# A change to a kernel

A Trainium2 kernel in raw Bass. Each change is traced through the code before it is run; then its result is given, and at the end why.

## The inputs

From the reference program:

~~~python
D_MODEL = 1024
BATCH = 1
SEQ = 1024
DEPTH = 1
MIX_WIDTH = D_MODEL
CONV_WIDTH = MIX_WIDTH // 2
CONV_GROUPS = 8
CONV_GROUP_DIM = CONV_WIDTH // CONV_GROUPS
CONV_K = 3
SB_WIDTH = MIX_WIDTH - CONV_WIDTH
SB_HEADS = 8
SB_HEAD_DIM = SB_WIDTH // SB_HEADS
Q_BLOCK = 128
PROJ_WIDTH = 3 * CONV_WIDTH + 3 * SB_WIDTH
N_GROUPS = 4
EXPERTS_PER_GROUP = 8
N_EXPERTS = N_GROUPS * EXPERTS_PER_GROUP
TOP_K = 2
D_EXPERT = D_MODEL // 2
DISPATCH_BLOCK = 256
EPS = 1e-6
kernel_name = "hymba_conv_stickbreak_hiermoe"
_drawn_inputs = setup_inputs
def setup_inputs(seed: int = 0) -> dict:
    key = jax.random.key(seed)
    ks = jax.random.split(key, 20)
    f32 = jnp.float32
    nrm = lambda k, shape, s: jax.random.normal(k, shape, f32) * s
    gain = lambda k, shape: 1.0 + 0.02 * jax.random.normal(k, shape, f32)
    return {
        "x": jax.random.normal(ks[0], (BATCH, SEQ, D_MODEL), f32),
        "norm_mix_w": gain(ks[1], (DEPTH, D_MODEL)),
        "w_in": nrm(ks[2], (DEPTH, D_MODEL, PROJ_WIDTH), D_MODEL ** -0.5),
        "conv_w": nrm(ks[3], (DEPTH, CONV_K, CONV_WIDTH), CONV_K ** -0.5),
        "q_norm_w": gain(ks[4], (DEPTH, SB_HEAD_DIM)),
        "k_norm_w": gain(ks[5], (DEPTH, SB_HEAD_DIM)),
        "group_norm_conv_w": gain(ks[6], (DEPTH, CONV_GROUPS, CONV_GROUP_DIM)),
        "group_norm_attn_w": gain(ks[7], (DEPTH, SB_HEADS, SB_HEAD_DIM)),
        "w_out": nrm(ks[8], (DEPTH, MIX_WIDTH, D_MODEL), MIX_WIDTH ** -0.5),
        "norm_ffn_w": gain(ks[9], (DEPTH, D_MODEL)),
        "w_group": nrm(ks[10], (DEPTH, D_MODEL, N_GROUPS), D_MODEL ** -0.5),
        "b_group": nrm(ks[11], (DEPTH, N_GROUPS), 0.01),
        "w_expert": nrm(ks[12], (DEPTH, D_MODEL, N_EXPERTS), D_MODEL ** -0.5),
        "b_expert": nrm(ks[13], (DEPTH, N_EXPERTS), 0.01),
        "w1": nrm(ks[14], (DEPTH, N_EXPERTS, D_MODEL, D_EXPERT), D_MODEL ** -0.5),
        "w3": nrm(ks[15], (DEPTH, N_EXPERTS, D_MODEL, D_EXPERT), D_MODEL ** -0.5),
        "w2": nrm(ks[16], (DEPTH, N_EXPERTS, D_EXPERT, D_MODEL), D_EXPERT ** -0.5),
    }
def setup_inputs(seed=0):
    import zlib
    import numpy as np
    out = dict(_drawn_inputs(seed))
    spreads = {}
    factors = {'q_norm_w': 4.857,
     'k_norm_w': 4.541,
     'group_norm_conv_w': 3.256,
     'group_norm_attn_w': 3.355,
     'norm_ffn_w': 3.024,
     'b_group': 6.345,
     'b_expert': 5.432}
    for name, (base, spread) in spreads.items():
        noise = np.random.default_rng([zlib.crc32(name.encode()), seed]).standard_normal(out[name].shape)
        drawn = base * np.exp(spread * noise) if base else spread * noise
        out[name] = __import__('jax').numpy.asarray(drawn.astype(out[name].dtype))
    for name, factor in factors.items():
        out[name] = (out[name] * factor).astype(out[name].dtype)
    return out
~~~

## The kernel

This version passes the check below. Parts that the changes do not touch are left out, as marked.

~~~python
from contextlib import ExitStack
import concourse.bass as bass
from concourse import mybir
F32 = mybir.dt.float32
F32R = mybir.dt.float32r
BF16 = mybir.dt.bfloat16
I32 = mybir.dt.int32
U32 = mybir.dt.uint32
ALU = mybir.AluOpType
ACT = mybir.ActivationFunctionType
AX = mybir.AxisListType
P = 128
BANK = 512
EPS = 1e-6
MASKED = -1e30
KIB = 1024
CHUNKS = (("k", 0), ("q", 0), ("c", 0), ("h", 0),
          ("k", 1), ("q", 1), ("b", 0), ("c", 1),
          ("k", 2), ("q", 2), ("h", 1), ("b", 1),
          ("k", 3), ("q", 3), ("c", 2), ("h", 2),
# ... lines 21 to 26 stand in the diff
                    group_norm_attn_w, w_out, norm_ffn_w, w_group, b_group, w_expert, b_expert,
                    w1, w3, w2, out):
    S, D = x.shape[1], x.shape[2]
    KT = D // P
    NT = S // P
    CW = conv_w.shape[2]
    CB = CW // P
    TAPS = conv_w.shape[1]
    HD = q_norm_w.shape[1]
    NCH = w_in.shape[2] // CW
    HALVES = S // BANK
    NG = w_group.shape[2]
    NE = w_expert.shape[2]
# ... lines 40 to 46 left out
    assert D == S == KT * P and CW == 4 * P and NCH == 6 and HALVES == 2 and F == BANK
    xv = x.rearrange("a (m p) d -> (a m) p d", p=P)
    outv = out.rearrange("a (m p) d -> (a m) p d", p=P)
    w_in_v = w_in.rearrange("a (p k) n -> p (a k) n", k=KT)
    w_out_v = w_out.rearrange("a (c p) n -> p (a c) n", p=P)
    w1_v = w1.rearrange("a e (p k) f -> (a e) p k f", k=KT)
    w3_v = w3.rearrange("a e (p k) f -> (a e) p k f", k=KT)
    w2_v = w2.rearrange("a e (p k) n -> (a e) p k n", k=FT)
    xn2_rows = nc.dram_tensor("xn2_rows", (S, D), F32, kind="Internal").ap()
    y_rows = nc.dram_tensor("y_rows", (PAIRS, D), F32, kind="Internal").ap()
    with ExitStack() as ctx:
        sem = lambda name: ctx.enter_context(nc.semaphore(name))
        ps_t = ctx.enter_context(nc.psum_tensor("ps", [P, 8, BANK], F32))
        ps = ps_t[:]
        psf = ps.rearrange("p a b -> p (a b)")
# ... lines 62 to 74 left out
        xnT_hi = at("xnT_hi", 0, [P, KT, S], F32R)
        xnT_lo = at("xnT_lo", 32, [P, KT, S], F32R)
        v = at("v", 64, [P, NT, CW])
        wv_hi = at("wv_hi", 80, [P, KT, CW], F32R)
        wv_raw = at("wv_raw", 96, [P, KT, CW])
        wv_lo = at("wv_lo", 96, [P, KT, CW], F32R)
        xt = [at(f"xt{i}", 128 + 4 * i, [P, D]) for i in range(2)]
        xn = [at(f"xn{i}", 136 + 4 * i, [P, D]) for i in range(2)]
        g1b = at("g1b", 144, [P, D])
        sq1 = at("sq1", 148, [P, D])
        w_hi = [at(f"w_hi{i}", 168 + 4 * i, [P, KT, P], F32R) for i in range(2)]
        w_raw = [at(f"w_raw{i}", 176 + 4 * i, [P, KT, P]) for i in range(2)]
        w_lo = [at(f"w_lo{i}", 176 + 4 * i, [P, KT, P], F32R) for i in range(2)]
# ... lines 88 to 100 left out
        w_out_hi = at("w_out_hi", 0, [P, 2 * CB, D], F32R)
        w_out_raw = at("w_out_raw", 32, [P, 2 * CB, D])
        w_out_lo = at("w_out_lo", 32, [P, 2 * CB, D], F32R)
        yT_hi = [at(f"yT_hi{i}", 80 + 4 * i, [P, 2 * CB, P], F32R) for i in range(2)]
        yT_lo = [at(f"yT_lo{i}", 88 + 4 * i, [P, 2 * CB, P], F32R) for i in range(2)]
        xn2 = [at(f"xn2_{i}", 64 + 4 * i, [P, D]) for i in range(2)]
        x2T = [at(f"x2T_{i}", 72 + 4 * i, [P, KT, P]) for i in range(2)]
        g2b = at("g2b", 160, [P, D])
        x2 = at("x2", 164.5, [P, NT, D])
        W1 = [at(f"W1_{i}", kib, [P, KT, F]) for i, kib in enumerate((112, 16))]
        W3 = [at(f"W3_{i}", kib, [P, KT, F]) for i, kib in enumerate((96, 32))]
        W2 = [at(f"W2_{i}", kib, [P, FT, D]) for i, kib in enumerate((0, 48))]
# ... lines 113 to 122 left out
        ident = start_at[:, S - P:S]
        same_head = keep("same_head", [P, P])
        eps = keep("eps", [P, 1])
        ss = keep("ss", [P, 2])
        rt = keep("rt", [P, 2])
        rr = keep("rr", [P, 2])
# ... lines 129 to 136 left out
        router_w = keep("router_w", [P, KT, LOG])
        g2_col = keep("g2_col", [P, KT])
# ... lines 139 to 144 left out
        g1_in = sem("g1_in")
        consts_made = sem("consts_made")
# ... lines 147 to 151 left out
        x_scaled = sem("x_scaled")
        x_turned = sem("x_turned")
        x_hi_made = sem("x_hi_made")
        x_lo_made = sem("x_lo_made")
        wv_landed = [sem(f"wv_landed{i}") for i in range(4)]
        wv_hi_made = sem("wv_hi_made")
# ... lines 158 to 197 left out
        TICKS = 3 * KT
# ... lines 199 to 232 left out
                    for _ in joint_rows[p]:
                        z_done.append(z_done[-1] + 2)
        Z = lambda use, h: ps[:, 2 * h + use % 2]
        z_reads = lambda n, h: z_before[n] + (h + 1) * halves(n)
        assert all(z_first[n] % 2 == 0 for n in range(UNITS) if halves(n) == 2)
        th = lambda n, h: sum(2 * halves(m) for m in range(n)) + h * halves(n)
        TB = lambda g: ps[:, 4 + g % 2]
        VB = 6
        row_gain = lambda r: gain_conv[:, r:r + 1] if r < CB else gain_attn[:, r - CB:r - CB + 1]
        rows_before = {1: 0, 2: 2, 3: 4}
        conv_done = {0: 1, 1: 2, 2: 3, 3: 4}
# ... lines 244 to 253 stand in the diff
                cols = slice(W_IN_BLOCK[kind] * CW + j * P, W_IN_BLOCK[kind] * CW + (j + 1) * P)
# ... lines 255 to 266 stand in the diff
                        sp.dma_start(k_gain[rows], k_norm_w.rearrange("a d -> d a")).then_inc(consts_in, 16)
                    with nc.allow_non_contiguous_dma(reason="small columns"):
                        sp.dma_start(gain_conv, group_norm_conv_w.rearrange("a (b g) d -> (g d) (a b)", g=2)).then_inc(consts_in, 16)
                        sp.dma_start(gain_attn, group_norm_attn_w.rearrange("a (b g) d -> (g d) (a b)", g=2)).then_inc(consts_in, 16)
                        for j in range(TAPS):
                            sp.dma_start(taps[:, j, :], conv_w[0, j].rearrange("(b p) -> p b", p=P)).then_inc(consts_in, 16)
                if m == 5:
                    with nc.allow_non_contiguous_dma(reason="small columns"):
                        sp.dma_start(router_w[:, :, 0:NG], w_group.rearrange("a (k p) g -> p (a k) g", k=KT)).then_inc(router_in, 16)
                        sp.dma_start(router_w[:, :, NG:], w_expert.rearrange("a (k p) g -> p (a k) g", k=KT)).then_inc(router_in, 16)
                        sp.dma_start(g2_col, norm_ffn_w.rearrange("a (k p) -> p (a k)", k=KT)).then_inc(router_in, 16)
                    sp.dma_start(router_b[:, 0:NG], b_group.partition_broadcast(P)[:, 0, :]).then_inc(router_in, 16)
                    sp.dma_start(router_b[:, NG:], b_expert.partition_broadcast(P)[:, 0, :]).then_inc(router_in, 16)
            for c in range(2, len(CHUNKS)):
                load_chunk(c)
            sp.wait_ge(filled, 2 * len(CHUNKS))
# ... lines 283 to 295 stand in the diff
            pool.memset(same_head[0:HD, 0:HD], 1.0).then_inc(consts_made, 1)
# ... lines 297 to 302 stand in the diff
            def keys_hi(r):
                pool.wait_ge(k_scaled, r + 1)
                pool.tensor_copy(k_hi[r % 2], k_new[r % 2]).then_inc(k_hi_made, 1)
            for c in range(PRE):
                chunk_hi(c)
            for p in range(NPAIR):
                keys_hi(p)
                for c in range(PRE + 4 * p, PRE + 4 * p + 4):
                    chunk_hi(c)
            pool.wait_ge(router_in, 16 * 5)
            pool.tensor_tensor(router_w, router_w, g2_col.unsqueeze(2).to_broadcast([P, KT, LOG]), ALU.mult).then_inc(router_scaled, 1)
            pool.wait_ge(scored, NT * (NPAIR - 1))
            pool.wait_ge(rows_scaled, 6)
            for m in range(2):
                for rows in (slice(0, CB - 1), slice(CB, LAST)):
                    pool.tensor_copy(yT_hi[m][:, rows], y_mix[:, rows, m * P:(m + 1) * P]).then_inc(y_hi_made, 1)
            for i, c in enumerate(OUT_ORDER):
                if i % 2 == 0:
                    pool.wait_ge(w_out_in[c // 2], 16)
                pool.tensor_copy(w_out_hi[:, c], w_out_raw[:, c]).then_inc(w_out_hi_made, 1)
            for i, row in enumerate((CB - 1, LAST)):
                pool.wait_ge(end_scaled, i + 1)
                for m in range(2):
                    pool.tensor_copy(yT_hi[m][:, row], y_mix[:, row, m * P:(m + 1) * P]).then_inc(y_hi_made, 1)
# ... lines 327 to 346 stand in the diff
                    pe.matmul(o, xnT_hi[:, k, rows], wv_lo[:, k], start=False, stop=False)
                    mm = pe.matmul(o, xnT_lo[:, k, rows], wv_hi[:, k], start=False, stop=(k == KT - 1))
                mm.then_inc(v_filled, 1)
            def project(first, last):
                for i in range(first, last):
                    g, (k, term) = i // TICKS, divmod(i % TICKS, 3)
                    c, h = divmod(g, 2)
                    if i % TICKS == 0:
                        if h == 0:
                            pe.wait_ge(w_lo_made, c + 1)
                        if PRE_GROUPS <= g:
# ... lines 358 to 361 left out
                    r = (xnT_hi, xnT_lo, xnT_hi)[term][:, k, h * BANK:(h + 1) * BANK]
                    mm = pe.matmul(ps[:, group_bank(g)], w, r, start=(i % TICKS == 0), stop=(i % TICKS == TICKS - 1))
# ... lines 364 to 384 left out
            def scores(n):
                p, t = n // NT, tile_of(n)
                cols = slice(t * P, (t + 1) * P)
# ... lines 388 to 390 left out
                for hf in range(halves(n)):
                    c0, c1 = hf * BANK, min((hf + 1) * BANK, length(n))
                    pe.wait_ge(z_read, z_done[z_first[n] + hf - 2])
                    for i, (qs, ks) in enumerate(((0, 0), (0, 1), (1, 0))):
                        for h in range(2):
                            rows = slice(h * HD, (h + 1) * HD)
                            mm = pe.matmul(Z(z_first[n] + hf, h)[:, 0:c1 - c0], q2[qs][rows, cols], k2[ks][rows, c0:c1],
                                           start=(i == 0), stop=(i == 2))
                mm.then_inc(scored, 1)
            def turn(n, h):
                pe.wait_ge(weighed, 2 * n + h + 1)
                for hf in range(halves(n)):
# ... lines 403 to 405 left out
                    for j in range(4 * hf, min(4 * hf + 4, length(n) // P)):
                        mm = pe.transpose(TB(g)[:, (j % 4) * P:(j % 4 + 1) * P], soft[h][:, S - length(n) + j * P:S - length(n) + (j + 1) * P], ident)
                    mm.then_inc(turned, 1)
            def values(n):
# ... lines 410 to 414 left out
                    pe.wait_ge(out_read, n // 4)
                for j in range(t + 1):
                    for h in range(2):
                        head = slice((2 * p + h) * HD, (2 * p + h + 1) * HD)
                        mm = pe.matmul(ps[h * HD:(h + 1) * HD, VB, (t % 4) * P:(t % 4 + 1) * P], v[:, j, head], probsT[h][:, j, :],
                                       start=(j == 0), stop=(j == t))
                mm.then_inc(valued, 1)
            def first_rows(chunks):
                for c in chunks:
                    if c == 0:
                        pe.wait_ge(y_lo_made, 2)
# ... lines 426 to 434 stand in the diff
            project(0, 5 * TICKS)
            sums_of_qk(0)
            project(5 * TICKS, PRE_GROUPS * TICKS)
            pe.wait_ge(v_read, NT)
            scores(0)
            for n in range(LIGHT):
                p, r = divmod(n, NT)
                scores(n + 1)
                if n:
                    values(n - 1)
                turn(n, 0)
# ... lines 446 to 465 left out
            for h in range(2):
                pe.matmul(ps[:, 2 * h], same_head, row3_sq[:, h * BANK:(h + 1) * BANK], start=True, stop=True).then_inc(end_summed, 1)
# ... lines 468 to 470 left out
            pe.matmul(ps[:, 7], same_head, last_sq[:, BANK:S], start=True, stop=True).then_inc(end_summed, 1)
# ... lines 472 to 474 left out
            pe.matmul(ps[:, 4], same_head, last_sq[:, 0:BANK], start=True, stop=True).then_inc(end_summed, 1)
            first_rows((5, 2, 6))
            pe.wait_ge(y_lo_made, 5)
            first_rows((CB - 1,))
            pe.wait_ge(y_lo_made, 7)
            first_rows((LAST,))
        def mix_act(act):
            def table(i):
                act.add_instruction(mybir.InstLoadActFuncSet(name=nc.get_next_instruction_name(), engine=act.engine, act_func_set_id=i, ins=[], outs=[]))
            def square_x(m):
                b = m % 2
                act.wait_ge(x_landed[b], 16 * (m // 2 + 1))
                act.activation(sq1, xt[b], ACT.Square, accum_out=ss[:, b:b + 1]).then_inc(x_squared, 1)
# ... lines 488 to 496 stand in the diff
            def take(g):
                kind, j = CHUNKS[g // 2]
                h, o = g % 2, ps[:, group_bank(g)]
                half = slice(h * BANK, (h + 1) * BANK)
                if kind not in ("k", "q"):
                    return
                act.wait_ge(filled, g + 1)
                if kind == "k":
                    if h == 0 and j >= 2:
                        act.wait_ge(scored, NT * (j - 1))
                    act.activation(k_sq[j % 2][:, half], o, ACT.Square).then_inc(k_squared, 1)
                    act.activation(k_new[j % 2][:, half], o, ACT.Copy).then_inc(bank_read[g % 2], 1)
                else:
# ... lines 510 to 512 left out
                    act.activation(q_hi[j % 2][:, half], o, ACT.Copy).then_inc(q_hi_made, 1)
            def roots_of_qk(r):
                n_sums = 3 * r + sum(2 * len(joint_rows[p]) for p in range(1, r - 1))
                act.wait_ge(sums_made, n_sums + 1)
                act.activation(q_log.rearrange("p t h -> p (t h)"), Z(sum_qk[r], 0)[:, 0:2 * NT], ACT.Ln, bias=eps, scale=1.0 / HD).then_inc(z_read, 1)
                for h in range(2):
                    act.wait_ge(sums_made, n_sums + 2 + h)
                    act.activation(q_sq[:, h * BANK:(h + 1) * BANK], Z(sum_qk[r] + 1, h), ACT.Ln, bias=eps, scale=1.0 / HD).then_inc(z_read, 1)
# ... lines 521 to 523 left out
            def roots_of_rows(p):
                n_sums = 3 * min(p + 2, NPAIR) + sum(2 * len(joint_rows[r]) for r in range(1, p))
                for i, (row, sq) in enumerate(joint_rows[p]):
                    for h in range(2):
                        act.wait_ge(sums_made, n_sums + 2 * i + h + 1)
                        act.activation(sq[:, h * BANK:(h + 1) * BANK], Z(sum_rows[p] + i, h), ACT.Ln, bias=eps, scale=1.0 / HD).then_inc(z_read, 1)
# ... lines 530 to 545 left out
            def open_unit(n, h):
# ... lines 547 to 554 left out
                z = psf[:, b * BANK:b * BANK + L]
                act.activation(kept[h][:, S - L:], z, ACT.Sigmoid, scale=down).then_inc(kept_made, 1)
                act.activation(soft[h][:, S - L:S - 1], z[:, 0:L - 1], ACT.Sigmoid, scale=up).then_inc(z_read, halves(n))
            def take_turned(n, h):
                for hf in range(halves(n)):
                    act.wait_ge(turned, th(n, h) + hf + 1)
                    if hf == 0 and n:
                        act.wait_ge(valued, n)
                    k0, k1 = 4 * hf, min(4 * hf + 4, length(n) // P)
                    act.activation(probsT[h][:, k0:k1, :], TB(th(n, h) + hf)[:, 0:(k1 - k0) * P].rearrange("p (k t) -> p k t", t=P),
                                   ACT.Copy).then_inc(turned_read, 1)
            def take_values(i):
                act.wait_ge(valued, 4 * i + 4)
                if i == 2 * (NPAIR - 1):
# ... lines 569 to 582 stand in the diff
                x_hi(m)
# ... lines 584 to 589 stand in the diff
            roots_of_qk(0)
            table(2)
            for h in range(2):
                open_unit(0, h)
            for n in range(UNITS):
                p, r = divmod(n, NT)
                if n:
                    for g in groups_in(n - 1, 1):
                        take(g)
                if p and r - (1 if p == NPAIR - 1 else 2) in (0, 1):
                    square_row(p, r - (1 if p == NPAIR - 1 else 2))
# ... lines 601 to 614 left out
                if r == JOIN[p]:
                    table(6)
# ... lines 617 to 620 left out
                    table(2)
                if n == UNITS - 2:
                    table(6)
            def log(sq, h, bank, i):
                act.wait_ge(end_summed, i)
                act.activation(sq[:, h * BANK:(h + 1) * BANK], ps[:, bank], ACT.Ln, bias=eps, scale=1.0 / HD).then_inc(end_logged, 1)
            def root(sq, cols, i):
                act.wait_ge(end_logged, i)
                act.activation(sq[:, cols], sq[:, cols], ACT.Exp, scale=-0.5).then_inc(end_inverse, 1)
            log(row3_sq, 0, 0, 1)
            log(row3_sq, 1, 2, 2)
            take_values(UNITS // 4 - 1)
            act.wait_ge(out_read, 2 * NPAIR)
            act.activation(last_sq[:, 0:BANK], y_mix[:, LAST, 0:BANK], ACT.Square).then_inc(end_squared, 1)
            log(last_sq, 1, 7, 3)
            root(row3_sq, slice(0, S), 2)
            log(last_sq, 0, 4, 4)
            root(last_sq, slice(0, BANK), 4)
            root(last_sq, slice(BANK, S), 4)
        def mix_dve(dve):
            def scale_x(m):
                b = m % 2
# ... lines 643 to 656 stand in the diff
                dve.tensor_tensor(wv_lo[:, ks], wv_raw[:, ks], wv_hi[:, ks].bitcast(F32), ALU.subtract).then_inc(wv_lo_made, 1)
            def chunk_lo(c):
                dve.wait_ge(w_hi_made, c + 1)
                dve.tensor_tensor(w_lo[c % 2], w_raw[c % 2], w_hi[c % 2].bitcast(F32), ALU.subtract).then_inc(w_lo_made, 1)
            def take(g):
                kind, j = CHUNKS[g // 2]
                h, o = g % 2, ps[:, group_bank(g)]
                half = slice(h * BANK, (h + 1) * BANK)
                if kind == "k":
                    return
                dve.wait_ge(filled, g + 1)
                if kind == "q":
                    dve.wait_ge(q_hi_made, 2 * j + h + 1)
                    dve.tensor_tensor(q_lo[j % 2][:, half], o, q_hi[j % 2][:, half].bitcast(F32), ALU.subtract).then_inc(bank_read[g % 2], 1)
# ... lines 671 to 674 left out
                elif kind == "h":
# ... lines 676 to 678 left out
                    dve.tensor_tensor(dst, o, dst, ALU.mult).then_inc(bank_read[g % 2], 1)
                    if h == 1:
                        for b in range(2):
                            dve.wait_ge(bank_read[b], g // 2 + 1)
                        dve.tensor_scalar(y_mix[:, j], u[:, 0:S], taps[:, 0, j:j + 1], None, ALU.mult).then_inc(conv_step, 1)
                        for tap in range(1, TAPS):
                            dve.wait_ge(conv_step, 3 * j + tap)
                            dve.scalar_tensor_tensor(y_mix[:, j], u[:, tap:tap + S], taps[:, tap, j:j + 1], y_mix[:, j],
                                                     ALU.mult, ALU.add).then_inc(conv_step, 1)
                else:
                    dve.wait_ge(conv_step, 3 * j + 3)
                    dve.tensor_tensor(y_mix[:, j, half], o, y_mix[:, j, half], ALU.mult).then_inc(bank_read[g % 2], 1)
            def scale_keys(r):
                dve.wait_ge(q_inverse, r + 1)
                dve.tensor_scalar(q_minus[r % 2], q_scale[r % 2], -1.0, None, ALU.mult).then_inc(q_minus_made, 1)
                dve.wait_ge(k_inverse, r + 1)
                dve.scalar_tensor_tensor(k_new[r % 2], k_new[r % 2], k_gain, q_sq, ALU.mult, ALU.mult).then_inc(k_scaled, 1)
            def keys_lo(r):
                dve.wait_ge(k_hi_made, r + 1)
                dve.tensor_tensor(k_lo[r % 2], k_new[r % 2], k_hi[r % 2].bitcast(F32), ALU.subtract).then_inc(k_ready, 1)
            def scale_rows(p):
                for i, (row, sq) in enumerate(joint_rows[p]):
                    dve.wait_ge(rows_inverse, rows_before[p] + i + 1)
                    dve.scalar_tensor_tensor(y_mix[:, row], y_mix[:, row], row_gain(row), sq, ALU.mult, ALU.mult).then_inc(rows_scaled, 1)
            def weigh(n, h):
                L = length(n)
                s, k, one = soft[h][:, S - L:], kept[h][:, S - L:], start_at[:, S - L:]
                if n == 0:
                    dve.wait_ge(soft_ends, 2)
                dve.wait_ge(kept_made, 2 * n + h + 1)
                back = k[:, ::-1]
                dve.tensor_tensor_scan(back, back, one[:, ::-1], 0.0, ALU.mult, ALU.max).then_inc(multiplied, 1)
                dve.wait_ge(multiplied, 2 * n + h + 1)
                dve.wait_ge(z_read, z_reads(n, h))
                dve.tensor_tensor(s[:, :L - 1], s[:, :L - 1], k[:, 1:], ALU.mult).then_inc(weighed, 1)
            def w_out_rest(c):
                dve.wait_ge(w_out_hi_made, OUT_ORDER.index(c) + 1)
# ... lines 716 to 731 stand in the diff
                    chunk_lo(1)
            dve.wait_ge(consts_in, 16 * 9)
            dve.tensor_scalar(k_gain, k_gain, float(HD) ** -0.5, None, ALU.mult).then_inc(gain_made, 1)
            dve.wait_ge(gain_made, 1)
            dve.tensor_tensor(k_gain, k_gain, q_gain, ALU.mult).then_inc(gain_made, 1)
            dve.wait_ge(gain_made, 2)
            chunk_lo(2)
            for g in range(2, 4):
                take(g)
            chunk_lo(3)
            take(4)
# ... lines 743 to 751 left out
            for n in range(UNITS):
# ... lines 753 to 760 left out
                if n == LIGHT:
                    for m in range(2):
                        for i, rows in enumerate((slice(0, CB - 1), slice(CB, LAST))):
# ... lines 764 to 784 left out
            dve.scalar_tensor_tensor(y_mix[:, CB - 1], y_mix[:, CB - 1], row_gain(CB - 1), row3_sq, ALU.mult, ALU.mult).then_inc(end_scaled, 1)
            for c in OUT_ORDER[6:8]:
                w_out_rest(c)
            for m in range(2):
                dve.wait_ge(y_hi_made, 5 + m)
                y_lo(dve, m, slice(CB - 1, CB))
            for i, cols in enumerate((slice(0, BANK), slice(BANK, S))):
                dve.wait_ge(end_inverse, i + 2)
                dve.scalar_tensor_tensor(y_mix[:, LAST, cols], y_mix[:, LAST, cols], row_gain(LAST), last_sq[:, cols], ALU.mult, ALU.mult).then_inc(end_scaled, 1)
            for m in range(2):
                dve.wait_ge(y_hi_made, 7 + m)
                y_lo(dve, m, slice(LAST, LAST + 1))
# ... lines 797 to 822 left out
        MB = lambda m, h: ps[:, ((1, 3), (2, 0))[m % 2][h]]
# ... lines 824 to 848 left out
        before = place("before", [P, P], BF16)
# ... lines 850 to 900 left out
        xg = [place(f"xg{i}", [P, D]) for i in range(2)]
        xT_hi = place("xT_hi", [P, KT, P], F32R)
        xT_lo = place("xT_lo", [P, KT, P], F32R)
# ... lines 904 to 907 left out
        y = [place(f"y{i}", [P, D]) for i in range(2)]
        PIECES = KT * F // D
        e_hi = at("e_hi", 80, [P, PIECES, D], F32R)
        e_lo = at("e_lo", 64, [P, PIECES, D], F32R)
        idx_token = [keep(f"idx_token{i}", [P, 1], I32) for i in range(2)]
        idx_pair = [keep(f"idx_pair{i}", [P, 1], I32) for i in range(2)]
        assert KT * F == FT * D
# ... lines 915 to 922 left out
        def pe_turn_x(pe, s, n, b, rounds):
            pe.wait_ge(s["gathered"][b], 16 * rounds)
            pe.wait_ge(s["xT_made"], n)
            for k in range(KT):
                mm = pe.transpose(psf[:, k * P:(k + 1) * P], xg[b][:, k:D:KT], ident)
            mm.then_inc(s["turned"], 1)
        def pe_product(pe, s, start, xs_hi, xs_lo, out, per_piece, last):
            for p in range(PIECES):
                pe.wait_ge(s["lo_made"], start + p + 1)
                for j in range(D // BANK):
                    k = p * per_piece + (j if per_piece > 1 else 0)
                    cols = slice(j * BANK, (j + 1) * BANK)
                    o = out[0] if per_piece > 1 else out[j]
                    pe.matmul(o, xs_hi[:, k], e_hi[:, p, cols], start=(k == 0), stop=False)
                    pe.matmul(o, xs_lo[:, k], e_hi[:, p, cols], start=False, stop=False)
                    mm = pe.matmul(o, xs_hi[:, k], e_lo[:, p, cols], start=False, stop=(k == last))
                mm.then_inc(s["freed"], 1)
        def pe_gate(pe, s, n, start):
            pe.wait_ge(s["xT_made"], n + 1)
            pe.wait_ge(s["silu"], n)
            pe_product(pe, s, start, xT_hi, xT_lo, [ps[:, 2]], 2, KT - 1)
        def pe_up(pe, s, n, start):
            pe.wait_ge(s["hidden"], n)
            pe_product(pe, s, start, xT_hi, xT_lo, [ps[:, 3]], 2, KT - 1)
        def pe_turn_hid(pe, s, n):
            pe.wait_ge(s["hidden"], n + 1)
            pe.wait_ge(s["hidT_made"], n)
            for k in range(FT):
                mm = pe.transpose(ps[:, 4, k * P:(k + 1) * P], hid[:, k:F:FT], ident)
            mm.then_inc(s["hid_turned"], 1)
        def pe_down(pe, s, n, start):
            pe.wait_ge(s["hidT_made"], n + 1)
            pe.wait_ge(s["y_made"], n)
            pe_product(pe, s, start, hidT_hi, hidT_lo, [ps[:, 5], ps[:, 6]], 1, FT - 1)
        def act_split(act, s, start, w):
            flat = w.rearrange("p k f -> p (k f)")
            for p in range(PIECES):
                act.wait_ge(s["freed"], start + p + 1)
                act.activation(e_hi[:, p], flat[:, p * D:(p + 1) * D], ACT.Copy).then_inc(s["hi_made"], 1)
        def dve_split(dve, s, start, w, pieces=range(PIECES)):
            flat = w.rearrange("p k f -> p (k f)")
            for p in pieces:
                dve.wait_ge(s["hi_made"], start + p + 1)
                dve.tensor_tensor(e_lo[:, p], flat[:, p * D:(p + 1) * D], e_hi[:, p], ALU.subtract).then_inc(s["lo_made"], 1)
        def act_xT(act, s, n):
            act.wait_ge(s["turned"], n + 1)
            act.activation(xT_hi.rearrange("p k t -> p (k t)"), psf[:, 0:D], ACT.Copy).then_inc(s["xT_hi_made"], 1)
        def dve_xT(dve, s, n):
            dve.wait_ge(s["xT_hi_made"], n + 1)
            dve.tensor_tensor(xT_lo.rearrange("p k t -> p (k t)"), psf[:, 0:D], xT_hi.rearrange("p k t -> p (k t)"),
                              ALU.subtract).then_inc(s["xT_made"], 1)
        def act_silu(act, s, n, gate_start):
            act.wait_ge(s["freed"], used(gate_start + PIECES))
            act.wait_ge(s["hidden"], n)
            act.activation(act_out, ps[:, 2], ACT.Silu).then_inc(s["silu"], 1)
        def act_y(act, s, n, b, rounds, down_start):
            act.wait_ge(s["freed"], used(down_start + PIECES))
            act.wait_ge(s["scattered"][b], 16 * rounds)
            act.activation(y[b], psf[:, 5 * BANK:7 * BANK], ACT.Copy).then_inc(s["y_made"], 1)
        def dve_hid(dve, s, n, up_start):
# ... lines 983 to 985 left out
            dve.tensor_tensor(hid, ps[:, 3], act_out, ALU.mult).then_inc(s["hidden"], 1)
        def dve_hidT(dve, s, n):
            dve.wait_ge(s["hid_turned"], n + 1)
            dve.tensor_copy(hidT_hi.rearrange("p k t -> p (k t)"), ps[:, 4]).then_inc(s["hidT_hi_made"], 1)
            dve.wait_ge(s["hidT_hi_made"], n + 1)
            dve.tensor_tensor(hidT_lo.rearrange("p k t -> p (k t)"), ps[:, 4], hidT_hi.rearrange("p k t -> p (k t)"),
                              ALU.subtract).then_inc(s["hidT_made"], 1)
# ... lines 993 to 1035 left out
        yy = [at(f"yy{m}", 8 * m, [P, 2, D]) for m in range(NT)]
# ... lines 1037 to 1039 left out
        def y_lo(dve, m, rows):
            dve.tensor_tensor(yT_lo[m % 2][:, rows], y_mix[:, rows, m * P:(m + 1) * P], yT_hi[m % 2][:, rows].bitcast(F32),
                              ALU.subtract).then_inc(y_lo_made, 1)
        def multiply(pe, m, h, chunks):
            o = MB(m, h)
            cols = slice(h * BANK, (h + 1) * BANK)
            for c in chunks:
                pe.matmul(o, yT_hi[m % 2][:, c], w_out_hi[:, c, cols], start=(c == 0), stop=False)
                pe.matmul(o, yT_hi[m % 2][:, c], w_out_lo[:, c, cols], start=False, stop=False)
                mm = pe.matmul(o, yT_lo[m % 2][:, c], w_out_hi[:, c, cols], start=False, stop=(c == LAST))
            if c == LAST:
                mm.then_inc(mixed, 1)
        with nc.Block(no_gpsimd_drain=True) as block:
            @block.sync
            def _(sp):
# ... lines 1055 to 1057 left out
                sp.dma_start(g2b, norm_ffn_w.partition_broadcast(P)[:, 0, :]).then_inc(g2_in, 16)
# ... lines 1059 to 1103 left out
            def _(pool):
# ... lines 1105 to 1132 left out
                pool.tensor_tensor(xn2[1], xn2[1], g2b, ALU.mult).then_inc(xn2_made, 1)
# ... lines 1134 to 1163 left out
            def _(pe):
                mix_pe(pe)
                def turn(m, h):
# ... lines 1167 to 1169 left out
                    for k in range(4):
                        mm = pe.transpose(ps[:, 4 + h, k * P:(k + 1) * P], x2[:, m, (4 * h + k) * P:(4 * h + k + 1) * P], ident)
                    mm.then_inc(x2_turned, 1)
                def route(m, h):
# ... lines 1174 to 1178 left out
                    for k in range(4 * h, 4 * h + 4):
                        mm = pe.matmul(ps[:, 6, m % 2 * P:m % 2 * P + LOG], x2T[m % 2][:, k], router_w[:, k], start=(k == 0), stop=(k == KT - 1))
                    if h:
                        mm.then_inc(logits_summed, 1)
                def count_before(i):
                    m0, m1 = GROUPS[i]
                    o = ps[:, RANK_BANK[i], 0:(m1 - m0) * NE]
                    pe.wait_ge(iotas, 10)
                    pe.wait_ge(chosen_made, i + 1)
                    for m in range(m0, m1):
                        cols = slice((m - m0) * NE, (m - m0 + 1) * NE)
                        mm = pe.matmul(o[:, cols], before, chosen[:, m], start=True, stop=(m == 0))
                        for j in range(m):
                            mm = pe.matmul(o[:, cols], ones, chosen[:, j], start=False, stop=(j == m - 1))
                    mm.then_inc(counted, 1)
                def count_all():
                    for j in range(NT):
                        mm = pe.matmul(ps[:, COUNT, 0:NE], ones, chosen[:, j], start=(j == 0), stop=(j == NT - 1))
                    mm.then_inc(counted, 1)
                def table(first, last):
                    for n in range(first, last):
                        pe.wait_ge(hot, 2 * n + 2)
                        pe.matmul(ps[:, TABLE, 0:COLS], of_slot[n % NOH], of_column[n % NOH],
                                  start=(n == 0), stop=(n == HOTS - 1)).then_inc(table_step, 1)
                for m in range(1, NT):
# ... lines 1204 to 1213 left out
                    if m == 6:
                        table(4, 8)
# ... lines 1216 to 1222 left out
                    if m == 5:
                        table(0, 4)
                    if m == 7:
                        table(8, 12)
# ... lines 1227 to 1237 left out
                table(12, 16)
                pe.wait_ge(listed, 1)
                pe.matmul(ps[0:1, 3, 0:P], over_col, ident, start=True, stop=True).then_inc(list_turned, 1)
# ... lines 1241 to 1269 left out
            def _(act):
                mix_act(act)
                def turned_out(m, h):
# ... lines 1273 to 1275 left out
                    act.activation(x2T[m % 2][:, 4 * h:4 * h + 4].rearrange("p k t -> p (k t)"), ps[:, 4 + h], ACT.Copy).then_inc(x2T_made, 1)
                def square(m):
# ... lines 1278 to 1283 left out
                    act.activation(rt[:, b:b + 1], ss[:, b:b + 1], ACT.Sqrt, bias=eps, scale=1.0 / D).then_inc(x2_rooted, 1)
# ... lines 1285 to 1295 left out
                act.activation(xn2[1], x2[:, NT - 1], ACT.Copy, scale=rr[:, 1:2]).then_inc(last_scaled, 1)
# ... lines 1297 to 1347 left out
            def _(dve):
# ... lines 1349 to 1353 left out
                def invert(m):
                    b = m % 2
                    dve.wait_ge(x2_rooted, m + 1)
                    dve.reciprocal(rr[:, b:b + 1], rt[:, b:b + 1]).then_inc(x2_inverse, 1)
                    dve.wait_ge(x2_inverse, m + 1)
                def scale(m):
                    b = m % 2
                    dve.scalar_tensor_tensor(xn2[b], x2[:, m], rr[:, b:b + 1], g2b, ALU.mult, ALU.mult).then_inc(xn2_made, 1)
                def next_rows(m):
                    if m < NT:
                        dve.wait_ge(y_hi_made, m + 7)
                        y_lo(dve, m, slice(0, 2 * CB))
                def bias(m):
                    b = m % 2
                    dve.wait_ge(logits_summed, m + 1)
                    dve.scalar_tensor_tensor(logits[:, m], ps[:, 6, b * P:b * P + LOG], rr[:, b:b + 1], router_b, ALU.mult, ALU.add).then_inc(logits_made, 1)
# ... lines 1370 to 1374 left out
                def first_max(src, n, w, tmp, largest, index):
                    largest = largest.unsqueeze(2).to_broadcast([P, w, n])
                    link(dve.tensor_tensor(tmp, src, largest, ALU.is_equal))
                    link(dve.scalar_tensor_tensor(tmp, tmp, -float(COLS), iota[:, 0:n].unsqueeze(1).to_broadcast([P, w, n]), ALU.mult, ALU.add))
                    link(dve.tensor_reduce(index, tmp, AX.X, ALU.min))
                def choose_group(i):
                    m0, m1 = GROUPS[i]
                    w, ms = m1 - m0, slice(m0, m1)
# ... lines 1383 to 1389 left out
                    if w == 1:
                        link(dve.scalar_tensor_tensor(picked[:, 0].rearrange("p g e -> p (g e)"), iota_owner, which_group[:, ms],
                                                      logits[:, m0, NG:], ALU.is_equal, ALU.mult))
                    else:
                        link(dve.tensor_tensor(of_group[:, 0:w], iota_pick[:, 0:NG].unsqueeze(1).to_broadcast([P, w, NG]),
                                               which_group[:, ms].unsqueeze(2).to_broadcast([P, w, NG]), ALU.is_equal))
                        link(dve.tensor_tensor(picked[:, 0:w], inside, of_group[:, 0:w].unsqueeze(3).to_broadcast([P, w, NG, EPG]), ALU.mult))
                    link(dve.tensor_reduce(sel[0][:, 0:w], picked[:, 0:w].rearrange("p m g e -> p m e g"), AX.X, ALU.add))
                    link(dve.tensor_reduce(top[1][:, ms], sel[0][:, 0:w], AX.X, ALU.max))
                def choose_experts(i):
                    m0, m1 = GROUPS[i]
                    w, ms = m1 - m0, slice(m0, m1)
# ... lines 1402 to 1404 left out
                    link(dve.scalar_tensor_tensor(sel[1][:, 0:w], of_choice[:, 0:w], MASKED, sel[0][:, 0:w], ALU.mult, ALU.add))
                    link(dve.tensor_reduce(top[2][:, ms], sel[1][:, 0:w], AX.X, ALU.max))
                    first_max(sel[1][:, 0:w], EPG, w, c8[:, 0:w], top[2][:, ms], which[:, 1, ms])
                    link(dve.scalar_tensor_tensor(expert[:, :, ms], which_group[:, ms].unsqueeze(1).to_broadcast([P, 2, w]), float(EPG),
                                                  which[:, :, ms], ALU.mult, ALU.add))
# ... lines 1410 to 1413 left out
                def rank(i):
                    m0, m1 = GROUPS[i]
                    w, ms = m1 - m0, slice(m0, m1)
                    earlier = ps[:, RANK_BANK[i], 0:w * NE].rearrange("p (m e) -> p m e", e=NE)
                    dve.wait_ge(counted, i + 1)
                    for k in range(2):
                        link(dve.tensor_tensor(ranked[:, k, 0:w], earlier, of_expert[:, k, 0:w], ALU.mult))
# ... lines 1421 to 1425 left out
                    link(dve.scalar_tensor_tensor(column[:, :, ms], part_i[:, :, ms], float(NE), expert[:, :, ms], ALU.mult, ALU.add))
                def one_hots(first, last):
                    for n in range(first, last):
# ... lines 1429 to 1432 left out
                        dve.tensor_scalar(of_column[n % NOH], iota_column, column[:, k, m:m + 1], pair_code[k][:, m:m + 1],
                                          ALU.is_equal, ALU.mult).then_inc(hot, 1)
                def slots(cols):
                    tab = ps[:, TABLE, cols]
                    link(dve.tensor_scalar(unused[:, cols], tab, 0.0, 4.0 * PAIRS, ALU.is_equal, ALU.mult))
                    link(dve.scalar_tensor_tensor(slot_pair[:, cols], tab, -1.0, unused[:, cols], ALU.add, ALU.add))
                    dve.tensor_scalar(slot_token[:, cols], slot_pair[:, cols], 1, None, ALU.arith_shift_right).then_inc(routed, 1)
# ... lines 1440 to 1478 left out
                dve.tensor_copy(x2T[1][:, 4:8].rearrange("p k t -> p (k t)"), ps[:, 5]).then_inc(x2T_made, 1)
# ... lines 1480 to 1488 left out
                slots(slice(0, NE))
                def flag_blocks():
                    dve.wait_ge(counted, 5)
                    link(dve.tensor_tensor(over, ps[:, COUNT, 0:NE].unsqueeze(1).to_broadcast([P, NBLK - 1, NE]), past, ALU.is_gt))
                    flags = over.rearrange("p b e -> p (b e)")
                    link(dve.tensor_tensor_scan(over_at, flags, flags, 0.0, ALU.add, ALU.max))
                    link(dve.scalar_tensor_tensor(over_sel, over_at, iota_p1, flags, ALU.is_equal, ALU.mult))
                    link(dve.tensor_tensor(over_sel, over_sel, iota[:, NE:COLS], ALU.mult))
                    dve.tensor_reduce(over_col, over_sel, AX.X, ALU.add).then_inc(listed, 1)
                def list_blocks():
                    dve.tensor_copy(over_n, over_at[0:1, (NBLK - 1) * NE - 1:(NBLK - 1) * NE]).then_inc(flagged, 1)
                    slots(slice(NE, COLS))
# ... lines 1501 to 1503 left out
                    dve.tensor_copy(over_list, ps[0:1, 3, 0:OVER + 1]).then_inc(over_ready, 1)
                def ask_gates():
                    dve.tensor_tensor(d4, logits[:, :, 0:NG], top[0].unsqueeze(2).to_broadcast([P, NT, NG]), ALU.subtract).then_inc(gates_asked, 1)
                    dve.tensor_tensor(e_diff, top[2], top[1], ALU.subtract).then_inc(gates_asked, 1)
                def make_gates():
                    dve.wait_ge(gates_exp, 2)
                    link(dve.tensor_reduce(p_group, e4, AX.X, ALU.add))
                    link(dve.scalar_tensor_tensor(gate[0], e_diff, 1.0, p_group, ALU.add, ALU.mult))
                    link(dve.reciprocal(gate[0], gate[0]))
                    link(dve.tensor_tensor(gate[1], gate[0], e_diff, ALU.mult))
# ... lines 1514 to 1550 left out
                for m in range(NT):
                    dve.wait_ge(y_back[m], 16)
                    for k in range(2):
                        if k:
                            dve.wait_ge(combined, 2 * m + 1)
                        dve.scalar_tensor_tensor(x2[:, m], yy[m][:, k], gate[k][:, m:m + 1], x2[:, m],
                                                 ALU.mult, ALU.add).then_inc(combined, 1)
        return dict(locals())
_INS = ['x', 'norm_mix_w', 'w_in', 'conv_w', 'q_norm_w', 'k_norm_w', 'group_norm_conv_w', 'group_norm_attn_w',
# ... lines 1560 to 1577 left out
~~~

## The check

Each version is built for the chip and then run in the instruction-level simulator with its race detector on. The run must end, and the outputs must be finite and agree with the reference within bounds. A version can fail by a data race, a semaphore race, a deadlock, NaN or inf, wrong values, a read of memory that it has not written, or a refusal by the build. The simulator fills memory that was never written with NaN and refuses most reads of bytes that still belong to an earlier tile. The race detector takes semaphore waits and drains, with what follows from them, as order. Queue order serves between TensorE's matmuls and transposes, except in the row-tile case below; on another engine it does not order a compute instruction's write after an earlier compute instruction's read, whatever the distance. It also counts as data races, when nothing orders them, two engines on one PSUM bank and 32-partition quadrant, reads included; two matmuls from different row tiles of one tiling mode into one bank and quadrant; and two Pool instructions in which different Q7 cores both read or both write the same 16 partitions, the cores being counted from each operand's start partition. A wait on an engine's compute instruction covers its earlier compute instructions. Most reads of SBUF or PSUM bytes last written under another tensor's name are refused, padding included.

## Change 1, to the kernel above

~~~diff
--- before.py
+++ after.py
@@ -21,6 +21,7 @@
           ("b", 2), ("c", 3), ("h", 3), ("b", 3))
 W_IN_BLOCK = {"b": 0, "c": 1, "h": 2, "q": 3, "k": 4, "v": 5}
 PRE = 4
+WARM = 28
 SHARE = ((8, 16),) * 8
 SHARE_LAST = ((24, 24),) * 4 + ((0, 0),) * 4
 def hymba_moe_layer(nc, x, norm_mix_w, w_in, conv_w, q_norm_w, k_norm_w, group_norm_conv_w,
@@ -244,10 +245,10 @@
         chunk_of = {c: i for i, c in enumerate(CHUNKS)}
         def mix_sp(sp):
             sp.dma_start(xt[0], xv[0]).then_inc(x_landed[0], 16)
+            sp.dma_start(g1b, norm_mix_w.partition_broadcast(P)[:, 0, :]).then_inc(g1_in, 16)
             for i in range(4):
                 sp.dma_start(wv_raw[:, 2 * i:2 * i + 2], w_in_v[:, 2 * i:2 * i + 2, W_IN_BLOCK["v"] * CW:]).then_inc(wv_landed[i], 16)
-                if i == 0:
-                    sp.dma_start(g1b, norm_mix_w.partition_broadcast(P)[:, 0, :]).then_inc(g1_in, 16)
+                if i == 1:
                     sp.dma_start(xt[1], xv[1]).then_inc(x_landed[1], 16)
             def load_chunk(c):
                 kind, j = CHUNKS[c]
@@ -255,12 +256,12 @@
                 if c >= 2:
                     sp.wait_ge(filled, 2 * (c - 1))
                 sp.dma_start(w_raw[c % 2], w_in_v[:, :, cols]).then_inc(w_landed[c % 2], 16)
-            load_chunk(0)
-            load_chunk(1)
             for m in range(2, NT):
-                sp.wait_ge(x_scaled, m - 1)
+                sp.wait_ge(x_scaled, 2 * (m - 1))
                 sp.dma_start(xt[m % 2], xv[m]).then_inc(x_landed[m % 2], 16)
-                if m == 2:
+                if m < 4:
+                    load_chunk(m - 2)
+                if m == 4:
                     for h in range(2):
                         rows = slice(h * HD, (h + 1) * HD)
                         sp.dma_start(q_gain[rows], q_norm_w.rearrange("a d -> d a")).then_inc(consts_in, 16)
@@ -283,13 +284,13 @@
             for j in (0, 2, 1, 3):
                 sp.dma_start(w_out_raw[:, 2 * j:2 * j + 2], w_out_v[:, 2 * j:2 * j + 2]).then_inc(w_out_in[j], 16)
         def mix_pool(pool):
+            pool.memset(eps, EPS).then_inc(consts_made, 1)
             pool.memset(start_at, 0.0).then_inc(consts_made, 1)
             pool.memset(same_head, 0.0).then_inc(consts_made, 1)
             for b in range(2):
                 pool.memset(soft[b][:, S - 1:S], 0.0).then_inc(soft_ends, 1)
-            pool.memset(eps, EPS).then_inc(consts_made, 1)
             pool.memset(u[:, 0:TAPS - 1], 0.0).then_inc(consts_made, 1)
-            pool.wait_ge(consts_made, 4)
+            pool.wait_ge(consts_made, 2)
             pool.affine_select(out=ident, in_=ident, compare_op=ALU.not_equal, fill=1.0, base=0,
                                pattern=[[-1, P]], channel_multiplier=1).then_inc(consts_made, 1)
             pool.wait_ge(consts_made, 5)
@@ -297,6 +298,9 @@
             pool.wait_ge(consts_made, 6)
             pool.memset(same_head[HD:P, HD:P], 1.0).then_inc(consts_made, 1)
             pool.wait_ge(consts_made, 7)
+            for i in range(4):
+                pool.wait_ge(wv_landed[i], 16)
+                pool.tensor_copy(wv_hi[:, 2 * i:2 * i + 2], wv_raw[:, 2 * i:2 * i + 2]).then_inc(wv_hi_made, 1)
             def chunk_hi(c):
                 pool.wait_ge(w_landed[c % 2], 16 * (c // 2 + 1))
                 pool.tensor_copy(w_hi[c % 2], w_raw[c % 2]).then_inc(w_hi_made, 1)
@@ -327,20 +331,24 @@
             pool.wait_ge(end_scaled, 3)
         def mix_pe(pe):
             def turn_x(m):
-                pe.wait_ge(x_scaled, m + 1)
-                if m >= 2:
-                    pe.wait_ge(x_lo_made, m - 1)
                 b = m % 2
-                for k in range(KT):
-                    t = pe.transpose(psf[:, b * D + k * P:b * D + (k + 1) * P], xn[b][:, k:D:KT], ident)
-                t.then_inc(x_turned, 1)
+                for h in range(2):
+                    pe.wait_ge(x_scaled, 2 * m + h + 1)
+                    if m >= 2:
+                        pe.wait_ge(x_lo_made, 2 * (m - 2) + h + 1)
+                    for k in range(4 * h, 4 * h + 4):
+                        t = pe.transpose(psf[:, b * D + k * P:b * D + (k + 1) * P], xn[b][:, k:D:KT], ident)
+                    t.then_inc(x_turned, 1)
             def make_v(m):
-                pe.wait_ge(x_lo_made, m + 1)
                 if m >= 2:
                     pe.wait_ge(v_read, m - 1)
                 rows = slice(m * P, (m + 1) * P)
                 o = ps[:, 4 + m % 2]
                 for k in range(KT):
+                    if m == 0 and k == 6:
+                        turn_x(1)
+                    if k % 4 == 0:
+                        pe.wait_ge(x_lo_made, 2 * m + k // 4 + 1)
                     if m == 0 and k % 2 == 0:
                         pe.wait_ge(wv_lo_made, k // 2 + 1)
                     pe.matmul(o, xnT_hi[:, k, rows], wv_hi[:, k], start=(k == 0), stop=False)
@@ -426,9 +434,13 @@
                     pe.wait_ge(w_out_lo_made, OUT_ORDER.index(c) + 1)
                     for h in range(2):
                         multiply(pe, 0, h, (c,))
+            pe.wait_ge(consts_made, 5)
+            for i in range(WARM):
+                pe.transpose(ps[:, 7, 0:P], ident, ident)
+            turn_x(0)
+            make_v(0)
             pe.wait_ge(consts_made, 7)
-            turn_x(0)
-            for m in range(NT):
+            for m in range(1, NT):
                 if m + 1 < NT:
                     turn_x(m + 1)
                 make_v(m)
@@ -488,9 +500,10 @@
                 act.wait_ge(x_squared, m + 1)
                 act.activation(rt[:, b:b + 1], ss[:, b:b + 1], ACT.Sqrt, bias=eps, scale=1.0 / D).then_inc(x_rooted, 1)
             def x_hi(m):
-                act.wait_ge(x_turned, m + 1)
-                act.activation(xnT_hi[:, :, m * P:(m + 1) * P], psf[:, m % 2 * D:(m % 2 + 1) * D].rearrange("p (k t) -> p k t", k=KT),
-                               ACT.Copy).then_inc(x_hi_made, 1)
+                for h in range(2):
+                    act.wait_ge(x_turned, 2 * m + h + 1)
+                    act.activation(xnT_hi[:, 4 * h:4 * h + 4, m * P:(m + 1) * P],
+                                   ps[:, 2 * (m % 2) + h].rearrange("p (k t) -> p k t", k=4), ACT.Copy).then_inc(x_hi_made, 1)
             def v_out(m):
                 act.wait_ge(v_filled, m + 1)
                 act.activation(v[:, m], ps[:, 4 + m % 2], ACT.Copy).then_inc(v_read, 1)
@@ -569,14 +582,11 @@
                     act.wait_ge(rows_scaled, rows_before[NPAIR - 1])
                 hf = 1 - i % 2
                 act.activation(y_mix[:, CB + i // 2, hf * BANK:(hf + 1) * BANK], ps[:, VB], ACT.Copy).then_inc(out_read, 1)
-            act.wait_ge(consts_made, 7)
+            table(3)
+            act.wait_ge(consts_made, 1)
             square_x(0)
+            x_hi(0)
             square_x(1)
-            for i in range(4):
-                act.wait_ge(wv_landed[i], 16)
-                act.activation(wv_hi[:, 2 * i:2 * i + 2], wv_raw[:, 2 * i:2 * i + 2], ACT.Copy).then_inc(wv_hi_made, 1)
-                if i == 1:
-                    x_hi(0)
             x_hi(1)
             for m in range(2, NT):
                 square_x(m)
@@ -584,6 +594,7 @@
                 v_out(m - 2)
             v_out(NT - 2)
             v_out(NT - 1)
+            act.wait_ge(consts_made, 7)
             for g in range(4):
                 take(g)
             table(6)
@@ -643,14 +654,16 @@
                 dve.wait_ge(x_rooted, m + 1)
                 dve.reciprocal(rr[:, b:b + 1], rt[:, b:b + 1]).then_inc(x_inverse, 1)
                 dve.wait_ge(x_inverse, m + 1)
-                if m >= 2:
-                    dve.wait_ge(x_turned, m - 1)
-                dve.scalar_tensor_tensor(xn[b], xt[b], rr[:, b:b + 1], g1b, ALU.mult, ALU.mult).then_inc(x_scaled, 1)
-            def x_lo(m):
-                dve.wait_ge(x_hi_made, m + 1)
-                cols = slice(m * P, (m + 1) * P)
-                dve.tensor_tensor(xnT_lo[:, :, cols], psf[:, m % 2 * D:(m % 2 + 1) * D].rearrange("p (k t) -> p k t", k=KT),
-                                  xnT_hi[:, :, cols].bitcast(F32), ALU.subtract).then_inc(x_lo_made, 1)
+                for h in range(2):
+                    if m >= 2:
+                        dve.wait_ge(x_turned, 2 * (m - 2) + 2)
+                    ks = lambda a: a.rearrange("p (c k) -> p c k", k=KT)[:, :, 4 * h:4 * h + 4]
+                    dve.scalar_tensor_tensor(ks(xn[b]), ks(xt[b]), rr[:, b:b + 1], ks(g1b), ALU.mult, ALU.mult).then_inc(x_scaled, 1)
+            def x_lo(m, h):
+                dve.wait_ge(x_hi_made, 2 * m + h + 1)
+                cols, ks = slice(m * P, (m + 1) * P), slice(4 * h, 4 * h + 4)
+                dve.tensor_tensor(xnT_lo[:, ks, cols], ps[:, 2 * (m % 2) + h].rearrange("p (k t) -> p k t", k=4),
+                                  xnT_hi[:, ks, cols].bitcast(F32), ALU.subtract).then_inc(x_lo_made, 1)
             def v_weights_lo(i):
                 dve.wait_ge(wv_hi_made, i + 1)
                 ks = slice(2 * i, 2 * i + 2)
@@ -716,16 +729,19 @@
                 dve.tensor_tensor(w_out_lo[:, c], w_out_raw[:, c], w_out_hi[:, c].bitcast(F32), ALU.subtract).then_inc(w_out_lo_made, 1)
             dve.wait_ge(g1_in, 16)
             scale_x(0)
+            x_lo(0, 0)
             v_weights_lo(0)
+            x_lo(0, 1)
+            v_weights_lo(1)
             scale_x(1)
-            v_weights_lo(1)
-            x_lo(0)
             v_weights_lo(2)
             v_weights_lo(3)
-            x_lo(1)
+            x_lo(1, 0)
+            x_lo(1, 1)
             for m in range(2, NT):
                 scale_x(m)
-                x_lo(m)
+                for h in range(2):
+                    x_lo(m, h)
                 if m == 3:
                     chunk_lo(0)
                 if m == 4:
~~~

### Trace

1. Diff inventory, in order.
- `WARM = 28` is a new constant.
- SP preamble: `g1b` is issued second and `xt[1]` after wv piece 1.
- SP loop: `load_chunk(0/1)` moves into m=2/3, the wait becomes `x_scaled, 2 * (m - 1)`, and the nine `consts_in` loads move to m=4.
- Pool: `eps` is filled first, the first wait drops from 4 to 2, and the four `wv_hi` copies (`wv_hi_made`) are added.
- PE: `turn_x` works in halves over banks 2b+h. `make_v` waits per four k and calls `turn_x(1)` at k=6. 28 transposes go into bank 7 behind `consts_made, 5`, and the wait for 7 moves behind `make_v(0)`.
- ACT: `x_hi` works in halves, `table(3)` is added, the first wait is 1, the wv copies are gone, and the wait for 7 moves before `take`.
- DVE: `scale_x` and `x_lo` work in halves, in a new preamble order.

2. `consts_made` recounted. All increments are Pool's: eps 1, start_at 2, same_head 3, u 4, affine_select 5, same_head corner 6, other corner 7. The two `soft` memsets count on `soft_ends`.
- `wait_ge(consts_made, 2)` before `affine_select` covers the start_at memset, which holds `ident`. The same_head and u memsets may still run, but they touch other bytes.
- The corner memset of same_head waits for 5, which covers the zero fill at 3.
- Could different Q7 cores meet? Only `same_head[HD:P, HD:P]` starts at partition 64, and waits 6 and 7 enclose it.
- Could ACT's wait for 1 be met by something other than eps? The first increment in Pool's single queue is the eps memset, so no other increment can be first. PE's wait for 5 is met by affine_select, likewise in order.

3. Uses formerly covered by the early wait for 7. Removing it from ACT leaves Square, Sqrt (reads eps, covered by 1) and Copy. PE's first use of `same_head` is after its wait for 7. DVE reads `u[:, 0:2]` only in an "h" take, after `filled`, which PE raises behind its wait for 7. `start_at` in `weigh` follows `kept_made`, raised by ACT after its own wait for 7. All are ordered.

4. Warm transposes: `pe.transpose(ps[:, 7, 0:P], ident, ident)`, F32 in and out, 128 columns, one bank. No other engine reads bank 7 before later PE products there, and those come in PE order. Every printed product opens with a start flag, so the has_written bits left set do no harm (the Trainium skill's PSUM page says first_mm clears them for the bank and quadrants).

5. Scaling halves. `ks` views column c*8+k, k in 4h..4h+3, as [P,128,4]. PE reads `xn[b][:, k:D:KT]`, columns k+8c. Half 0 supplies k=0..3 and half 1 supplies k=4..7, so `x_scaled` 2m+h+1 is the correct count. DVE writes half 1 while PE reads half 0: do these collide? The bytes are disjoint, interleaved in 16-byte runs. The passing code already lets ACT write `xnT_hi[:, :, 128:256]` while PE reads `xnT_hi[:, k, 0:128]`, also interleaved ranges, so exact patterns are evidently compared.

6. Reuse of xn, xt, rr, rt, ss.
- m=2: `xn[0]` is rewritten after `x_turned` ≥ 2, both halves of m=0. m=7: ≥ 12, both halves of m=5.
- SP overwrites `xt[0]` at m=2 after `x_scaled` ≥ 2, and at m=7 `xt[1]` after 12, which is m=5 finished. ACT's Square read precedes its Sqrt, which DVE waited for.
- `rr[:, 0]` is rewritten by reciprocal(2), an earlier read on the same engine. DVE passed `x_hi_made` 2 in `x_lo(0, 1)`, which implies `x_turned` 2 and `x_scaled` 2, so the reads are closed. For m=3, `x_lo(1, 1)` does the same with 4.
- `rt[:, 0]` and `ss[:, 0]` at square_x(2): ACT has passed `x_turned` 2 in `x_hi(0)`, which follows reciprocal(0), which waited for Sqrt(0). `sq1` writes are separated by the `x_squared` waits.

7. PSUM banks of the turns. The transpose offset b*1024+k*128 lies in bank 2b+k//4; ACT and DVE read `ps[:, 2 * (m % 2) + h]` as four 128-column groups, which matches. Could ACT and DVE meet on one bank? `x_lo(m, h)` waits for `x_hi_made` 2m+h+1, so DVE follows ACT. PE rewrites bank h at m=2 after `x_lo_made` h+1, and bank 2+h at m=7 (m-2=5) after 11+h. Both readers are done. The halves in parallel use different banks.

8. `make_v`. k=0 waits 2m+1 and k=4 waits 2m+2 for its four k; for m=7 these are 15 and 16. `turn_x(1)` inside the open group of bank 4 writes banks 2 and 3, so bank 4's bits stay. `v_read` m-1 still guards banks 4/5. After `make_v(7)`, `x_lo_made` is 16, so the `Z` products may take over banks 0 to 3 and project may read all of xnT.

9. wv split on Pool. Piece i waits `wv_landed[i]`, F32 to F32R by `pool.tensor_copy`, the same form as `chunk_hi`, with SBUF on both sides. DVE waits `wv_hi_made` i+1 before writing `wv_lo` over `wv_raw` piece i, so Pool's read is over. PE reaches `wv_hi` through `wv_lo_made`. No cross-name read arises.

10. Deadlock by hand, start.
- ACT: square(0) → x_hi(0) needs PE turn 0, which needs Pool 5 and DVE scale(0), which needs x_rooted 1 and g1_in. Free.
- DVE: x_lo(0,0), wv 0, x_lo(0,1), wv 1, then scale(1) needs x_rooted 2, after ACT's x_hi(0). Free. wv 2 and 3 need only Pool.
- PE: k=0, 2, 4 need wv_lo_made 1, 2, 3; k=6 needs x_scaled 3, 4, raised by DVE before wv 2. Then wv_lo_made 4 precedes `x_lo(1, 0)`. No cycle.
- ACT x_hi(1) needs x_turned 3, 4, raised inside make_v(0).

11. Deadlock, middle. In PE iteration m=2, turn_x(3) needs scale(3), which needs x_rooted 4. ACT's square(3) stands after v_out(0), needing v_filled 1 only. make_v(2) needs v_read 1 and x_lo_made 5, 6. Free. In the last iteration, m=7, make_v(7) needs v_read 6, from v_out(5) after x_hi(7), whose turn was issued in iteration 6. Free.

12. Chunk loads. SP m=2 waits x_scaled 2 and m=3 waits 4; DVE `chunk_lo(0)` comes after m=3's x_lo, `chunk_lo(1)` at m=4. Pool's chunk_hi follows the wv copies, which wait for DMAs issued earlier. The nine loads at m=4 (4+2+3) follow x_scaled 6; DVE wants 144 only after its loop. `w_landed[0]` for chunk 2 still follows `filled` 2. No semaphore mixes two loads at a partial count.

13. `table(3)`: the contents of set 3 are not printed. A scalar-engine page of the Trainium skill says the back end puts a load before any activation that needs one; the passing code had no explicit load here, so Square and Sqrt relied on that. An explicit load ahead of them removes nothing. A small doubt remains over the set number.

14. Weighing. No fault was found. The riskiest new access is DVE's second-half write into `xn[b]` beside PE's first-half read, closed by the disjoint columns of `ks` and `xn[b][:, k:D:KT]`; next is the shortened constants wait, closed by Pool's order of increments. Elided lines could use the rescaled semaphores, but the printed uses are all converted. The forecast is a pass.

Verdict before the run: it passes the check (chance of passing: 88 in 100).

### Result

The version passed the check. It also gave the right result on a Trainium2 chip.

## Why change 1 passed

A near version deadlocked:

~~~text
DeadlockException: Deadlock detected!
simulate(): machine quiescent with 61 timeline(s) still parked — deadlock:
  core 0 I-224: parked on SemWait { wait: SyncWait { sync_type: semaphore, id: 110, ant_name: Some("x_scaled"), wait_mode: sem_ge_imm, wait_value: Some(6), wait_reg: None }, receive_overhead_ns: 0 }
  core 0 I-4746: parked on SemWait { wait: SyncWait { sync_type: semaphore, id: 111, ant_name: Some("x_turned"), wait_mode: sem_ge_imm, wait_value: Some(3), wait_reg: None }, receive_overhead_ns: 8 }
[cut]
~~~

From that version to this one:

~~~diff
--- before.py
+++ after.py
@@ -346,4 +346,6 @@
                 o = ps[:, 4 + m % 2]
                 for k in range(KT):
+                    if m == 0 and k == 6:
+                        turn_x(1)
                     if k % 4 == 0:
                         pe.wait_ge(x_lo_made, 2 * m + k // 4 + 1)
@@ -438,5 +440,4 @@
             turn_x(0)
             make_v(0)
-            turn_x(1)
             pe.wait_ge(consts_made, 7)
             for m in range(1, NT):
@@ -735,7 +736,7 @@
             scale_x(1)
             v_weights_lo(2)
+            v_weights_lo(3)
             x_lo(1, 0)
             x_lo(1, 1)
-            v_weights_lo(3)
             for m in range(2, NT):
                 scale_x(m)
~~~

The place most easily broken is start-up, where PE, ACT and DVE wait on each other. In `make_v(0)`, `if m == 0 and k == 6:` runs `turn_x(1)` before `pe.wait_ge(wv_lo_made, k // 2 + 1)`, which asks for 4. On DVE, `v_weights_lo(3)` stands ahead of `x_lo(1, 0)`.

The near version had neither order. PE reached k = 6 in `make_v(0)` and needed `wv_lo_made` 4, with `turn_x(1)` queued behind it. DVE makes that fourth increment in `v_weights_lo(3)`, which stood after `x_lo(1, 0)`. That waits for `x_hi_made` 3, and ACT raises it only after `x_turned` 3, from `turn_x(1)`. This closes a cycle PE, DVE, ACT, PE.

The message shows the wait for `x_turned` 3, which is ACT's in `x_hi(1)`. The wait for `x_scaled` 6 is likely SP's at m = 4, `2 * (m - 1)`: only four increments exist after two scaled rows, so it is a consequence. The PE and DVE waits are in the cut part and follow from the code.

The deciding rule comes from the code: an in-order queue cannot reach an increment behind its own blocked wait. By the code either reordering alone opens the cycle (not run separately).

The trace in hindsight. The forecast was right. Step 10 decided it: x_scaled 3 and 4 come before wv pieces 2 and 3, `turn_x(1)` comes before the wait for `wv_lo_made` 4, and "wv_lo_made 4 precedes `x_lo(1, 0)`". The last two are the orders that the near version lacked; the first holds in both versions. Step 5 rested on an inference from the passing code about interleaved ranges, and step 13 on an unprinted table set; the simulator pass settles the first for its race detector, and the right result on the chip fits `table(3)` being harmless there. Step 14 ranked the second-half write into `xn[b]` as riskiest; the near version's run shows the start-up order was the place that broke.

To carry over. When a start-up sequence is split into halves and reordered over several engines, write each queue's waits and increments in order and check that no increment another engine waits for stands behind a wait that can be met only after that engine has passed its own wait.
